# A change to a kernel

A Trainium2 kernel in raw Bass. Each change is traced through the code before it is run; then its result is given, and at the end why.

## The inputs

From the reference program:

~~~python
D_MODEL = 1024
BATCH = 1
SEQ = 512
DEPTH = 2
DEC_BATCH = 8
DEC_SEQ = 1
PAST_LEN = 1024
PAGE_SIZE = 128
DN_HEADS = 4
DN_DK = 128
DN_DV = 128
DN_CONV = 4
DN_CHUNK = 64
DA_HEADS = 4
DA_DH = 64
DA_DV = 2 * DA_DH
FFN_DIM = ((8 * D_MODEL // 3 + 127) // 128) * 128
PLE_DIM = 256
Q_BLOCK = 128
RMS_EPS = 1e-6
DN_QK = DN_HEADS * DN_DK
DN_V = DN_HEADS * DN_DV
DN_CONV_CH = 2 * DN_QK + DN_V
DA_QK = DA_HEADS * 2 * DA_DH
DA_V = DA_HEADS * DA_DV
IN_WIDTHS = (DN_CONV_CH, DN_V, DN_HEADS, DN_HEADS, DA_QK, DA_QK, DA_V, D_MODEL, D_MODEL)
D_IN = DN_CONV_CH + DN_V + 2 * DN_HEADS + 2 * DA_QK + DA_V + 2 * D_MODEL
kernel_name = "hybrid_deltanet_diffattn_macaron_step"
~~~

The reference program's inputs, by name, type and shape:

~~~text
x_prompt: float32 [1, 512, 1024]
x_sample: float32 [8, 1, 1024]
cache_k: float32 [2, 80, 128, 4, 128]
cache_v: float32 [2, 80, 128, 4, 128]
state_delta: float32 [2, 8, 4, 128, 128]
state_conv: float32 [2, 8, 3, 1536]
page_table: int32 [8, 8]
p_prompt: float32 [2, 1, 512, 256]
p_sample: float32 [2, 8, 1, 256]
norm_ffn1: float32 [2, 1024]
ffn1_w1: float32 [2, 1024, 2816]
ffn1_w3: float32 [2, 1024, 2816]
ffn1_w2: float32 [2, 2816, 1024]
norm_mix: float32 [2, 1024]
w_in: float32 [2, 1024, 5640]
dn_conv_w: float32 [2, 4, 1536]
dn_a_log: float32 [2, 4]
dn_dt_bias: float32 [2, 4]
dn_norm: float32 [2, 128]
da_lambda_q1: float32 [2, 64]
da_lambda_k1: float32 [2, 64]
da_lambda_q2: float32 [2, 64]
da_lambda_k2: float32 [2, 64]
da_norm: float32 [2, 128]
w_a: float32 [2, 512, 1024]
w_b: float32 [2, 512, 1024]
w_o: float32 [2, 1024, 1024]
norm_ffn2: float32 [2, 1024]
ffn2_w1: float32 [2, 1024, 2816]
ffn2_w3: float32 [2, 1024, 2816]
ffn2_w2: float32 [2, 2816, 1024]
norm_ple: float32 [2, 1024]
w_ple_gate: float32 [2, 1024, 1024]
w_ple: float32 [2, 256, 1024]
norm_final: float32 [1024]
~~~

## The kernel

This version passes the check below. Parts that the changes do not touch are left out, as marked.

~~~python
import math
from contextlib import ExitStack
import numpy as np
import concourse.bass as bass
from concourse import mybir
ALU = mybir.AluOpType
ACT = mybir.ActivationFunctionType
AXX = mybir.AxisListType.X
F32 = mybir.dt.float32
R32 = mybir.dt.float32r
I32 = mybir.dt.int32
P = 128
D = 1024
KD = D // P
SEQ = 512
NSEQ = 8
T = SEQ + NSEQ
HT = T // 2
DEPTH = 2
# ... lines 20 to 38 left out
NEG = -1.0e30
C_ID, C_ONE, C_SLOPE, C_LI, C_OML, C_EPS, C_FOLD, NCC = 0, 128, 256, 260, 262, 264, 266, 274
B_UP1, B_IN, B_GATE, B_O, B_UP2, B_PLE, NB = 0, 38, 52, 64, 68, 106, 112
# ... lines 42 to 105 left out
class Track:
    def __init__(self, sem, steps, iters, bias):
        self.sem, self.steps, self.iters, self.bias, self.count = sem, steps, iters, bias, 0
    def at(self, step, layer, i=0):
        n = len(self.steps)
        return layer * (self.iters * n) + i * n + (self.bias + self.steps.index(step) + 1)
    def on(self, step, layer):
        self.count = self.count + 1
        assert self.at(step, layer) == self.bias + self.count, (step, layer, self.count)
        return self.sem
    def begin(self, layer, i=0):
        n = len(self.steps)
        return layer * (self.iters * n) + i * n + self.bias
def hybrid_trunk(nc, A, O):
    ctx = ExitStack()
    with ctx:
        base = [(nc.sbuf_base + 31) // 32 * 32]
        def at(name, shape, dt, offset):
            return nc.alloc_sbuf_tensor_at(name, shape, dt, offset=offset)
# ... lines 125 to 139 left out
        CC = sb("CC", [P, NCC])
        R = sb("R", [P, T])
# ... lines 142 to 149 left out
        UHa, ULa = (at(n, [P, 4, 512], R32, ring_at + 8192 * k) for k, n in enumerate(("UHa", "ULa")))
# ... lines 151 to 158 left out
        wodd = (at("wodd", [P, 4, 512], F32, odd_at), at("wodd2", [P, 3, 512], F32, pt_at))
        PT = sb("PT", [P, 2, T])
        PTl = at("PTl", [P, 2, T], R32, pt_at)
        raw_at = top.at
# ... lines 163 to 168 stand in the diff
        tmp_at = top.at
        ta = sb("ta", [P, 2, T])
        tb_at = top.at
        tb = sb("tb", [P, 2, T])
        PTh = at("PTh", [P, 2, T], R32, top.at - size([P, 2, T]))
        g_at = top.at
        Gh = sb("Gh", [P, KF, T], R32)
# ... lines 176 to 181 stand in the diff
        GX = at("GX", [P, 4, HT], F32, g_at + 8 * T * 4)
        xt_at, pw_at = (gl_at + 16 * T * 4, gl_at), (gl_at + 8 * T * 4, g_at)
        XT = [at(f"XT{i}", [P, 2, 4, HT], R32, o) for i, o in enumerate(xt_at)]
        PWh, PWl = ([at(f"{n}{i}", [P, 4, 512], R32, o + k * 8192) for i, o in enumerate(pw_at)] for k, n in enumerate(("PWh", "PWl")))
        SS = [at(f"SS{i}", [P, 4, HT], F32, o) for i, o in enumerate((g_at + 4 * T * 4, g_at + 6 * T * 4, gl_at + 20 * T * 4))]
# ... lines 187 to 250 left out
        bias = [at(f"bias{n}", [P, SEQ], F32, o) for n, o in enumerate((h_at + 2 * T * 4, tmp_at))]
# ... lines 252 to 269 left out
        pu = at("pu", [P, KD, T], F32, gl_at)
        yr = Region(g_at)
        yT = yr.sb("yT", [P, KD, T])
        ps = ctx.enter_context(nc.psum_tensor("ps", [P, 8, 512], F32))
        ident = CC[:, C_ID:C_ID + P]
        ones = CC[:, C_ONE:C_ONE + P]
        eps = CC[:, C_EPS:C_EPS + 1]
        def sem(name):
            return ctx.enter_context(nc.semaphore(name))
# ... lines 279 to 281 left out
        FREE = 2
        raw_ready = [sem("raw_ready0"), sem("raw_ready1")]
        hi_done = sem("hi_done")
        split_done = sem("split_done")
# ... lines 286 to 294 left out
        sum_ready = sem("sum_ready")
        rt_ready = sem("rt_ready")
# ... lines 297 to 301 left out
        up_sum, up_hi, up_lo, up_form, up_copy = (sem(n) for n in ("up_sum", "up_hi", "up_lo", "up_form", "up_copy"))
# ... lines 303 to 305 left out
        NORMS = 4
        def stand(eng, name):
            eng.sem_inc(passed[name], 1)
        def pair(b):
            return ps[:, b:b + 2, 0:HT]
        def halves(t):
            return t.rearrange("p (a c) -> p a c", a=2)
        def track(name, steps, iters=1, bias=0):
            return Track(sem(name), steps.split(), iters, bias)
        levels = range(1, LV)
# ... lines 316 to 322 stand in the diff
        half_product, half_evac2, half_gate, half_x, half_sq, half_sum, half_root = (
            sem(n) for n in ("half_product", "half_evac2", "half_gate", "half_x", "half_sq", "half_sum", "half_root"))
        cv_ready = sem("cv_ready")
        cv_done = sem("cv_done")
# ... lines 327 to 374 left out
        def page_index(sp_, n):
            return sp_.value_load(pages[0:1, n:n + 1], min_val=0, max_val=A["cache_v"].shape[1] - 1)
# ... lines 377 to 384 left out
            eng.wait_ge(k_load[t % 4], (L * 8 + t // 4 + 1) * 64)
        def up_first(L, hid):
            return (2 * L + hid) * KF
        def plain(L, hid):
# ... lines 389 to 394 stand in the diff
        @block.sync
        def _(sp_):
            def load(L, n, p, src, cols=2048):
                sp_.wait_ge(split_done, L * NB + (n + 1))
                half = cols // 2
                for a0 in (0, half):
                    sp_.dma_start(raw[:, p, a0:a0 + half], src[:, a0:a0 + half]).then_inc(raw_ready[p], 16)
            def up_load(L, nb, up, n, q):
                sp_.dma_start(WF[n % 2][q][:, 0:3:2, :], up[L, n][:, 1024 * q:1024 * (q + 1)].rearrange("p (a c) -> p a c", a=2)
                              ).then_inc(raw_ready[n % 2], 16)
            def ffn(L, nb, up, down, hid):
                for n in range(0 if L or hid else 1, KF):
                    if n == 1:
                        sp_.wait_ge(block_done, L * NB + nb + FREE)
                    else:
                        sp_.wait_ge(split_done, L * NB + nb + (n or 1) + 1)
                    for q in range(2):
                        up_load(L, nb, up, n, q)
                for n in range(2 * KD):
                    sp_.wait_ge(split_done, L * NB + nb + KF + (n if n > 1 else 0) + 1)
                    if n == 1:
                        sp_.wait_ge(up_sum, 3 * formed(L, hid, KF - 1) + 1)
                    for a0 in (0, 11 * P // 2):
                        sp_.dma_start(rawd[n % 2][:, a0:a0 + 11 * P // 2], down[L, n][:, a0:a0 + 11 * P // 2]
                                      ).then_inc(raw_ready[n % 2], 16)
                    if hid and n == 1:
                        sp_.wait_ge(split_done, L * NB + nb + KF + FREE)
                        sp_.dma_start(PT[:, :, :], A["p"][L]).then_inc(p_load, 16)
            def seq(L, n0, n1):
                for n in range(n0, n1):
                    load(L, n, n % 2, A["w_in"][L, n - B_IN])
            def state_load(L, b):
                sp_.dma_start(st[b][:, :, :], A["state_delta"][L, 4 * b:4 * b + 4].rearrange("s h k v -> k s h v")
                              ).then_inc(st_load[b], 16)
            def state_store(L, b):
                sp_.wait_ge(s_dve.sem, s_dve.at(f"o{b}3", L))
                sp_.dma_start(O["delta_sample"][L, 4 * b:4 * b + 4].rearrange("s h k v -> k s h v"), st[b][:, :, :]
                              ).then_inc(st_out[b], 16)
# ... lines 433 to 441 stand in the diff
            sp_.dma_start(lrow[:, :], A["par"][:, G_LAM:NG]).then_inc(late_loads, 16)
            sp_.dma_start(pages[:, :], A["page_table"].rearrange("(o s) g -> o (s g)", o=1)).then_inc(late_loads, 16)
            for L in range(DEPTH):
                ffn(L, 0, A["ffn1_up"], A["ffn1_down"], 0)
                seq(L, B_IN, B_IN + 2)
                sp_.wait_ge(evac, L * NE + (FREE + 30))
                sp_.dma_start(CM[:, :], A["const_mix"]).then_inc(cm_load, 16)
                sp_.dma_start(scin[:, :, :], A["state_conv"][L]).then_inc(sc_load, 16)
                sp_.dma_start(wba[:, :, :], A["w_ba"][L]).then_inc(ba_load, 16)
# ... lines 451 to 455 left out
                if L == 0:
                    sp_.wait_ge(late_loads, 32)
# ... lines 458 to 461 left out
                sp_.wait_ge(evac, L * NE + 42 + FREE)
                sp_.dma_start(O["kv"][L], U[:, U_K:U_K + 2 * H, :]).then_inc(kv_out, 16)
                sp_.wait_ge(block_done, L * NB + (B_GATE - 1 + FREE))
                for t in range(2):
                    cache_pages(sp_, A["cache_k"], L, t, known)
                sp_.wait_ge(split_done, L * NB + (B_GATE - 1 + FREE))
                state_load(L, 1)
                sp_.wait_ge(block_done, L * NB + (B_GATE + FREE))
                state_load(L, 0)
                for t in range(2, 4):
                    cache_pages(sp_, A["cache_k"], L, t, known)
                for t in range(4, 16):
                    sp_.wait_ge(q_pe.sem, q_pe.at(f"k{t - 4}", L))
                    cache_pages(sp_, A["cache_k"], L, t, known)
                    if t == 15:
                        state_store(L, 0)
                for t in range(16, 32):
                    sp_.wait_ge(q_pe.sem, q_pe.at(f"k{t - 4}" if t < 20 else f"v{t - 20}", L))
                    cache_pages(sp_, A["cache_v"], L, t, known)
                    if t == 19:
                        state_store(L, 1)
                    if t == 23:
                        for b in range(2):
                            sp_.wait_ge(st_out[b], L * 16 + 16)
                        load(L, B_GATE, 0, A["w_gate"][L, 0])
# ... lines 487 to 491 left out
                load(L, B_GATE + 1, 1, A["w_gate"][L, 1])
                sp_.wait_ge(a_pe.sem, a_pe.at("out3", L))
                for n in range(2, 8):
                    load(L, B_GATE + n, n % 2, A["w_gate"][L, n])
                for n in range(4):
                    load(L, B_GATE + 8 + n, n % 2, A["w_ab"][L, n])
                for n in range(4):
                    load(L, B_O + n, n % 2, A["w_o"][L, n])
                ffn(L, B_UP2, A["ffn2_up"], A["ffn2_down"], 1)
                for n in range(2):
                    load(L, B_PLE + n, n, A["w_ple"][L, n], cols=1024)
                for n in range(4):
                    load(L, B_PLE + 2 + n, n % 2, A["w_ple_gate"][L, n])
# ... lines 505 to 519 left out
        def part(b):
            return slice(CH * b, CH * (b + 1))
        def cell(x, h):
            return slice((2 * x + h // 2) * CH, (2 * x + h // 2 + 1) * CH)
        def turn(h):
            return 2 * (h % 2) + h // 2
        def wide(y, h):
            return slice((2 * y + h // 2) * P, (2 * y + h // 2 + 1) * P)
# ... lines 528 to 540 left out
        def _(pe):
            def product(slot, cols, ks, ms, rh, rl, bank, starts=True, stops=True, before=None, k0=0, at=0, done=block_done):
                for k in range(ks):
                    if before:
                        before(k)
                    for m in range(ms):
                        o = at + k * cols + m * P
                        h, l = whi[:, slot, o:o + P], wlo[:, slot, o:o + P]
                        for n, (w, x) in enumerate(((h, rh), (h, rl), (l, rh))):
                            for c in range(2):
                                last = nc.tensor.matmul(ps[:, bank + 2 * m + c, 0:HT], w,
                                                        x[:, k0 + k, c * HT:(c + 1) * HT],
# ... lines 553 to 555 left out
            def split_ready(L, n):
                pe.wait_ge(split_done, L * NB + n + (FREE + 1))
            def banks_ready(L, u):
                pe.wait_ge(evac, L * NE + u + 1)
            def h_wait(L, nj):
                def wait(k):
                    pe.wait_ge(h_ready, L * NHS + (FREE + KD * (nj // 2) + k + 1))
                    if k == KD - 1:
                        norm_sum(L, nj)
                return wait
            def block8(L, n, u, p, nj, k=KD, rh=Hh, rl=Hl, before=None, k0=0):
                split_ready(L, n)
                banks_ready(L, u)
                if p == 1 and nj is not None:
                    pe.wait_ge(rt_ready, L * NORMS + (nj + 1))
                product(p, 256, k, 2, rh, rl, 4 * p, before=before, k0=k0)
            def block_low(L, n, u, i, mid=None):
                split_ready(L, n)
                for m in range(2):
# ... lines 575 to 579 left out
                    elif i:
                        pe.wait_ge(evac, L * NE + u + FREE)
                    for k in range(KD):
# ... lines 583 to 586 left out
                        for t, (w, x) in enumerate(((h, Hh), (h, Hl), (l, Hh))):
                            for c in range(2):
                                last = nc.tensor.matmul(ps[:, 2 * m + c, 0:HT], w, x[:, k, c * HT:(c + 1) * HT],
                                                        start=k == 0 and t == 0, stop=k == KD - 1 and t == 2)
                    last.then_inc(block_done if m else half_done, 1)
                    if m == 0 and mid:
                        mid()
            def norm_sum(L, nj):
# ... lines 595 to 600 stand in the diff
                last.then_inc(sum_ready, 1)
            def first_pair(L, n, u, nj):
                block8(L, n, u, 0, nj, before=h_wait(L, nj))
                block8(L, n + 1, u + 1, 1, nj)
            WH = [UHa[:, 0, :], UHa[:, 1, :], UHa[:, 3, :], UHa[:, 2, :], UHb[:, 2, :], UHb[:, 0, :], UHb[:, 1, :]]
            WL = [ULa[:, 0, :], ULa[:, 1, :], ULa[:, 3, :], ULa[:, 2, :], ULb[:, 2, :], ULb[:, 0, :], ULb[:, 1, :]]
# ... lines 607 to 609 left out
            def up_waits(L, nb, ub, hid, n, f):
                g, s = up_first(L, hid), formed(L, hid, 0)
                if f == 0:
                    pe.wait_ge(up_lo, 2 * n + (2 * g + 1))
                    pe.wait_ge(evac, L * NE + n + (ub + 1))
# ... lines 615 to 617 left out
                elif f == 4:
                    pe.wait_ge(split_done, n + (L * NB + nb + FREE + 1))
# ... lines 620 to 622 left out
            def up_product(p, f):
                for i in range(4):
                    w = slice(i * P, (i + 1) * P)
                    for t, (a, x) in enumerate(((WH[f], XH[f]), (WH[f], XL[f]), (WL[f], XH[f]))):
                        last = nc.tensor.matmul(ps[:, 4 * p + BANK[f], 0:HT], a[:, w], x[:, i, :],
# ... lines 628 to 630 left out
            def up_block(L, nb, ub, hid, n, p, before=None):
                for f in range(7):
                    up_waits(L, nb, ub, hid, n, f)
                    if before and f == 1:
                        before()
                    up_product(p, f)
# ... lines 637 to 646 stand in the diff
                    else:
                        xs = [(XT[hid][:, 0], XT[hid][:, 1]), (XR[:, 0], XR[:, 3])]
                    if before:
                        before(k)
                    for m, q in ((0, odd), (1, 3 - odd)):
                        for t in range(3):
                            a = l if t == 2 else h
                            for c in range(2):
                                x = xs[c][t == 1]
                                last = nc.tensor.matmul(ps[:, 4 * p + 2 * m + c, 0:HT], a[:, q, w], x[:, i, :],
                                                        start=k == 0 and t == 0, stop=k == KD - 1 and t == 2)
                        if k == KD - 1:
                            last.then_inc(block_done if m else up_form, 1 if m else 6)
            def ffn(L, nb, ub, nj, hid):
                x = 2 * L + hid
                np = plain(L, hid)
                def raw_part(k):
# ... lines 664 to 675 stand in the diff
                        up_block(L, nb, ub, hid, 2 * i + p, p)
                low = L * 2 * KF + hid * KF + FREE
                def eleventh(k):
                    if k == 10:
                        pe.wait_ge(gl_done, low + 11)
                for q in range(2):
                    for hf in range(2):
                        for j in range(4):
                            split_ready(L, nb + KF + 8 * q + 4 * hf + j)
                            if hf == 0:
                                pe.wait_ge(evac, L * NE + FREE + ub + (KF + j + 1 if q else KF - 1 + j // 2))
                            pe.wait_ge(gl_done, low + (KF if q or hf else 10))
                            product(j % 2, P, 11, 1, Gh, Gl, 2 * j, starts=hf == 0, stops=hf == 1, k0=11 * hf,
                                    before=eleventh if q + hf + j == 0 else None)
            def tr(out, in_, rows=P):
                return nc.tensor.transpose(out, in_, CC[0:rows, C_ID:C_ID + rows])
# ... lines 692 to 697 stand in the diff
                with pe.Fori(1, 3) as i:
                    for p in range(2):
                        block8(L, 38 + 2 * i + p, 30 + 2 * i + p, p, 1)
                def l2_sum(i, p):
# ... lines 702 to 706 left out
                    for c in range(2):
                        last = nc.tensor.matmul(ps[:, 4 + c, 0:HT], ones, tb[:, p, c * HT:(c + 1) * HT],
# ... lines 709 to 713 left out
                pe.wait_ge(evac, L * NE + (37 + FREE))
                for k in range(KD // 4):
                    for c in range(2):
                        for g in range(4):
                            last = nc.tensor.matmul(ps[32 * g:32 * g + 32, 4 + c, 0:HT], wbg[:, 4 * k + g, :],
                                                    X[:, 4 * k + g, c * HT:(c + 1) * HT], start=k == 0, stop=k == KD // 4 - 1)
# ... lines 720 to 873 left out
                def probs():
# ... lines 875 to 878 left out
                    nc.tensor.matmul(ps[:, 7, 256:288], ones, Co[:, :], start=True, stop=True).then_inc(q_pe.on("p", L), 1)
# ... lines 880 to 1061 left out
                def head_sum(k):
# ... lines 1063 to 1067 left out
                    for c in range(2):
                        last = nc.tensor.matmul(ps[:, 4 + 2 * (k % 2) + c, 0:HT], ones, tb[:, k % 2, c * HT:(c + 1) * HT],
# ... lines 1070 to 1078 left out
                pe.wait_ge(evac, L * NE + (52 + FREE))
# ... lines 1080 to 1098 left out
                def ple_sum(k):
                    if k == 5:
                        banks_ready(L, 99)
                        norm_sum(L, 3)
                for i in range(4):
                    split_ready(L, B_PLE + 2 + i)
                    banks_ready(L, 98 + i)
                    if i == 1:
                        pe.wait_ge(rt_ready, L * NORMS + 4)
# ... lines 1108 to 1113 left out
            for c in range(2):
                for k in range(KD):
                    o = k * 256 + P
                    h, l = whi[:, 1, o:o + P], wlo[:, 1, o:o + P]
                    for n, (w, x) in enumerate(((h, Hh), (h, Hl), (l, Hh))):
                        last = nc.tensor.matmul(ps[:, 6 + c, 0:HT], w, x[:, k, c * HT:(c + 1) * HT],
                                                start=k == 0 and n == 0, stop=k == KD - 1 and n == 2)
                last.then_inc(half_product, 1)
            for c in range(2):
                pe.wait_ge(half_evac2, c + 1)
                pe.wait_ge(acc_ready, DEPTH * NH - 1)
                nc.tensor.matmul(ps[:, 6 + c, 0:HT], ones, accu[:, c * HT:(c + 1) * HT], start=True, stop=False)
                pe.wait_ge(half_sq, c + 1)
                nc.tensor.matmul(ps[:, 6 + c, 0:HT], ones, ta[:, 1, c * HT:(c + 1) * HT], start=False, stop=True
                                 ).then_inc(half_sum, 1)
        def split_chunk_act(act, L, nj, m, par, ready):
# ... lines 1130 to 1132 left out
            nc.scalar.activation(col(Hh, m), Xc(m), ACT.Copy, scale=gain(L, nj, m)).then_inc(hh_ready, 1)
        def split_chunk_dve(dve, L, nj, m, par):
# ... lines 1135 to 1138 left out
            nc.vector.scalar_tensor_tensor(out=col(Hl, m), in0=Xc(m), scalar=gain(L, nj, m), in1=col(Hh, m).bitcast(F32),
                                           op0=ALU.mult, op1=ALU.subtract).then_inc(h_ready, 1)
# ... lines 1141 to 1146 left out
        def gain(L, nj, m):
            return gains[:, bass.ds((L * NORMS + nj) * KD + m, 1)]
        def raw_act(act, L, nj, hid, m):
            i = m // 2
            if m % 2:
                nx = nc.scalar.activation(XR[:, 1:3, i, :], halves(X[:, m, :]), ACT.Copy, scale=gain(L, nj, m))
            else:
                nc.scalar.activation(XT[hid][:, 0, i, :], X[:, m, 0:HT], ACT.Copy, scale=gain(L, nj, m))
                nx = nc.scalar.activation(XR[:, 0, i, :], X[:, m, HT:T], ACT.Copy, scale=gain(L, nj, m))
            nx.then_inc(hx_hraw, 1)
        def raw_dve(dve, L, nj, hid, m):
            i = m // 2
            dve.wait_ge(hx_hraw, 8 * (2 * L + hid) + m + 1)
            def less(out, x, hi):
                return nc.vector.scalar_tensor_tensor(out=out, in0=x, scalar=gain(L, nj, m), in1=hi.bitcast(F32),
                                                      op0=ALU.mult, op1=ALU.subtract)
            if m % 2:
                nx = less(XR[:, 4:6, i, :], halves(X[:, m, :]), XR[:, 1:3, i, :])
            else:
                less(XT[hid][:, 1, i, :], X[:, m, 0:HT], XT[hid][:, 0, i, :])
                nx = less(XR[:, 3, i, :], X[:, m, HT:T], XR[:, 0, i, :])
            nx.then_inc(hx_raw, 1)
        def square_act(act, L, nj, m):
            if m > 1:
                act.wait_ge(acc_ready, L * NH + KD * nj + m - 1)
            nc.scalar.activation(ta[:, m % 2, :], X[:, m, :], ACT.Square).then_inc(sq_ready, 1)
        def square_dve(dve, L, nj, m):
            dve.wait_ge(sq_ready, L * NH + KD * nj + m + 1)
            nc.vector.tensor_tensor(accu[:, :], accu[:, :], ta[:, m % 2, :], ALU.add).then_inc(acc_ready, 1)
            dve.drain()
        def staged(L, hid, i):
            return SS[i][:, :, :] if L and not hid and i < 3 else HS0[:, 4:8, i, :]
        def form_scaled(act, L, nj, hid, i):
            if i:
                act.wait_ge(hx_sum, 4 * (2 * L + hid) + i)
            for q in range(2):
                nx = nc.scalar.activation(GX[:, 2 * q:2 * q + 2, :], halves(X[:, 2 * i + q, :]), ACT.Copy,
                                          scale=gain(L, nj, 2 * i + q))
            nx.then_inc(hx_gain, 1)
        def form_sums(dve, L, hid, i):
# ... lines 1187 to 1189 left out
            V.tensor_tensor(s[:, 0:2, :], GX[:, 1:3, :], GX[:, 0:1, :].broadcast_to([P, 2, HT]), ALU.subtract)
            dve.drain()
            V.scalar_tensor_tensor(out=s[:, 2, :], in0=s[:, 1, :], scalar=-1.0, in1=GX[:, 1, :], op0=ALU.mult, op1=ALU.subtract)
            dve.drain()
            V.scalar_tensor_tensor(out=s[:, 3, :], in0=GX[:, 3, :], scalar=-1.0, in1=s[:, 2, :], op0=ALU.mult, op1=ALU.subtract
                                   ).then_inc(hx_sum, 1)
        def form_high(act, L, hid, i):
            act.wait_ge(hx_sum, 4 * (2 * L + hid) + i + 1)
            nc.scalar.activation(HS[:, 0:4, i, :], staged(L, hid, i), ACT.Copy).then_inc(hx_hsum, 1)
        def form_low(dve, L, hid, i):
            dve.wait_ge(hx_hsum, 4 * (2 * L + hid) + i + 1)
            dve.drain()
            nc.vector.tensor_tensor(HS[:, 4:8, i, :], staged(L, hid, i), HS[:, 0:4, i, :].bitcast(F32), ALU.subtract
                                    ).then_inc(hx_all, 1)
        @block.scalar
        def _(act):
            def A_(out, in_, func, **kw):
                return nc.scalar.activation(out, in_, func, **kw)
            def hi(L, n, p, i_half, cols=2048):
                act.wait_ge(block_done, L * NB + n + 1)
                act.wait_ge(raw_ready[p], L * (NB // 2 * 32) + i_half * 32 + 32)
# ... lines 1211 to 1226 stand in the diff
                elif g == 2:
                    act.wait_ge(block_done, L * NB + nb + n - 1 + FREE + 1)
                else:
                    act.wait_ge(up_form, 6 * (up_first(L, hid) + n - 1) + 2 * g + 2)
                act.wait_ge(up_sum, 3 * formed(L, hid, n) + g + 1)
                w = WF[n % 2]
                if g == 2:
                    A_(UHb[:, :, :], w[1][:, :, :], ACT.Copy).then_inc(hi_done, 1)
                else:
                    A_(UHa[:, 2 * g:2 * g + 2, :], w[0][:, 2 * g:2 * g + 2, :], ACT.Copy).then_inc(up_hi, 1)
            def up_out(L, hid, n, f):
# ... lines 1238 to 1241 left out
                to, bank = {0: (ps[:, 4 * p + 1, 0:HT], 2), 1: (tb[:, p, A1], 3), 2: (tb[:, p, A0], 2), 4: (ps[:, 4 * p, 0:HT], 2)}[f]
                A_(to, ps[:, 4 * p + bank, 0:HT], ACT.Copy).then_inc(up_copy, 1)
# ... lines 1244 to 1246 left out
            def gate_high(L, hid, n):
                act.wait_ge(g_ready, up_first(L, hid) + n + 1)
                A_(Gh[:, n, :], G0[:, n, :], ACT.Copy).then_inc(gh_done, 1)
            def down_high(L, n, s, cols=11 * P):
                act.wait_ge(block_done, L * NB + n + 1)
                act.wait_ge(raw_ready[s % 2], (L * NB + n) // 2 * 32 + 32)
                A_(whi[:, s % 2, 0:cols], rawd[s % 2][:, :], ACT.Copy).then_inc(hi_done, 1)
            def ffn(L, nb, ub, nj, hid):
                np = plain(L, hid)
                def next_high(n, g):
                    if n < np:
                        plain_high(L, nb, hid, n, g)
                    elif n < KF:
                        up_high(L, nb, hid, n, g)
                for n in range(KF):
                    if n >= np:
                        up_high(L, nb, hid, n, 2)
                        if n == 1:
                            act.wait_ge(rt_ready, L * NORMS + (nj + 1))
# ... lines 1266 to 1294 left out
                for s in range(2 * KD):
                    if hid and s == 14:
                        act.wait_ge(p_load, L * 16 + 16)
                        A_(PTh[:, :, :], PT[:, :, :], ACT.Copy).then_inc(p_act.sem, 1)
# ... lines 1299 to 1302 left out
                    if s % 8 > 3:
                        m = s // 8 * 4 + s % 4
                        split_chunk_act(act, L, nj + 1, m, m % 2, x_ready(L, ub + KF + m))
                hi(L, nb + KF + 17, 1, nb // 2 + 19, cols=1024 if hid else 2048)
                if hid:
# ... lines 1308 to 1324 stand in the diff
            act.wait_ge(start_dve, 1)
            A_(lsum[:, :], lsum[:, :], ACT.Exp).then_inc(start_act, 1)
            for L in range(DEPTH):
                ffn(L, 0, 0, 0, 0)
# ... lines 1329 to 1338 left out
                for k in range(KD):
                    last = A_(wbg[:, k, :], wba[:, k, :], ACT.Copy, scale=gain(L, 1, k))
# ... lines 1341 to 1346 left out
                def l2_root(i, p):
# ... lines 1348 to 1350 left out
                    A_(halves(ta[:, p, :]), pair(4), ACT.Sqrt, bias=eps).then_inc(l_act.sem, 1)
# ... lines 1352 to 1364 left out
                A_(sp[:, :, :], sp[:, :, :], ACT.Exp, scale=-1.0)
                act.drain()
                A_(sp[:, :, :], sp[:, :, :], ACT.Ln, bias=1.0).then_inc(t_act.on("softplus", L), 1)
# ... lines 1368 to 1395 left out
                def values(p):
                    act.wait_ge(d_pe.sem, d_pe.at(f"vt{p}", L))
                    A_(Vt[:, p, :], ps[:, 1 + 2 * (p % 2), :], ACT.Copy).then_inc(d_act.on(f"vt{p}", L), 1)
                def first(G):
                    act.wait_ge(d_pe.sem, d_pe.at(f"u0{G}", L))
                    A_(Ui[:, G, :], ps[:, UB[G], :], ACT.Copy).then_inc(d_act.on(f"u0{G}", L), 1)
                def level_w(l, G):
                    act.wait_ge(d_pe.sem, d_pe.at(f"w{l}{G}", L))
                    A_(W[:, G, :], ps[:, WB[G], :], ACT.Copy).then_inc(d_act.on(f"w{l}{G}", L), 1)
                def level_u(l, G):
                    act.wait_ge(d_pe.sem, d_pe.at(f"u{l}{G}", L))
                    A_(Ui[:, G, :], ps[:, UB[G], :], ACT.Copy).then_inc(d_act.on(f"u{l}{G}", L), 1)
                def att_tok(h):
# ... lines 1409 to 1411 left out
                    A_(vtok[:, h % 2, :], ps[:, 6, :], ACT.Copy).then_inc(a_act.on(f"vt{h}", L), 1)
                def att_exp(h, q):
                    n = (q + 1) * P
                    act.wait_ge(a_dve.sem, a_dve.at(f"max{h}{q}", L))
                    for m in range(2):
                        last = A_(sc[:, q % 2, m, 0:n], sc[:, q % 2, m, 0:n], ACT.Exp, scale=SCALE, bias=nm[:, q % 2, m:m + 1],
                                  accum_out=sm[:, q % 2, m:m + 1])
                    last.then_inc(a_act.on(f"exp{h}{q}", L), 1)
                def att_tr(h, q):
                    act.wait_ge(a_pe.sem, a_pe.at(f"at{h}{q}", L))
                    A_(aT[:, 0:q + 1, q * P:(q + 1) * P], ps[:, 6, 0:(q + 1) * P].rearrange("p (t c) -> p t c", c=P), ACT.Copy
                       ).then_inc(a_act.on(f"at{h}{q}", L), 1)
                def att_out(h):
                    act.wait_ge(a_pe.sem, a_pe.at(f"out{h}", L))
                    A_(U[:, U_Q + h, 0:SEQ], ps[:, 7, :], ACT.Copy).then_inc(a_act.on(f"out{h}", L), 1)
                def scan_copy(n):
                    act.wait_ge(d_pe.sem, d_pe.at(f"c{n}", L))
                    A_(Vt[:, 0, n % 2 * 256:(n % 2 + 1) * 256], ps[:, 1 + n % 2, 256:512], ACT.Copy).then_inc(d_act.on(f"c{n}", L), 1)
                def scan_out(p):
                    act.wait_ge(d_pe.sem, d_pe.at(f"o{p}", L))
                    A_(U[:, 8:12, p * P:(p + 1) * P].rearrange("p h (y t) -> p h y t", y=2),
                       ps[:, 7, :].rearrange("p (y h t) -> p h y t", y=2, h=H), ACT.Copy).then_inc(d_act.on(f"o{p}", L), 1)
                def normal(m):
                    A_(Hh[:, m, :], X[:, m, :], ACT.Copy, scale=gain(L, 1, m)).then_inc(hg_done, 1)
# ... lines 1436 to 1445 left out
                first(0)
                first(1)
                for l in levels:
                    level_w(l, 0)
                    level_w(l, 1)
                    if l == LV - 1:
                        act.wait_ge(q_dve.sem, q_dve.at("max", L))
                        A_(Es[:, :], Es[:, :], ACT.Exp, scale=SCALE, bias=nms[:, 0:1], accum_out=ls[:, 0:1])
                        A_(eo[:, :], own[:, :], ACT.Exp, scale=SCALE, bias=nms[:, 0:1]).then_inc(q_act.on("exp", L), 1)
# ... lines 1455 to 1481 left out
                A_(Osb[:, :], ps[:, 3, :], ACT.Copy).then_inc(q_act.on("os", L), 1)
# ... lines 1483 to 1494 left out
                def head_root(k):
# ... lines 1496 to 1498 left out
                    A_(halves(ta[:, k % 2, :]), pair(4 + 2 * (k % 2)), ACT.Sqrt, scale=1.0 / P, bias=eps).then_inc(n_act.on(f"rt{k}", L), 1)
                def head_high(k):
                    act.wait_ge(n_dve.sem, n_dve.at(f"y{k}", L))
                    A_(Yh[:, k, :], U[:, 8 + k if k < 4 else U_Q + k - 4, :], ACT.Copy).then_inc(n_act.on(f"yh{k}", L), 1)
                head_square(0)
                for j in range(8):
# ... lines 1505 to 1508 left out
                    act.wait_ge(evac, L * NE + (44 + j) + (FREE + 1))
# ... lines 1510 to 1512 left out
                for i in range(4):
                    hi(L, B_GATE + 10 + i, i % 2, 31 + i // 2)
                    act.wait_ge(g_dve.sem, g_dve.at(f"m{i}", L))
                    A_(Mh[:, 2 * i:2 * i + 2, :], sg[:, 0, 2 * i:2 * i + 2, :], ACT.Copy).then_inc(g_act.on(f"h{i}", L), 1)
                for i in range(4):
# ... lines 1518 to 1522 left out
                    for m in (2 * i, 2 * i + 1):
                        square_act(act, L, 2, m)
# ... lines 1525 to 1527 left out
                    if i == 2:
                        for q in range(2):
                            plain_high(L, B_UP2, 1, 0, q)
                ffn(L, B_UP2, 64, 2, 1)
                for i in range(3):
                    if i < 2:
                        hi(L, B_PLE + 4 + i, i % 2, B_PLE // 2 + 2 + i // 2)
                    act.wait_ge(evac, L * NE + (98 + i) + (FREE + 1))
# ... lines 1536 to 1547 left out
                if L + 1 < DEPTH:
                    raw_act(act, L + 1, 0, 0, 6)
                    for q in range(2):
                        plain_high(L + 1, 0, 0, 0, q)
                    act.wait_ge(evac, L * NE + 101 + (FREE + 1))
# ... lines 1553 to 1556 left out
            def gate_half(c):
                act.wait_ge(half_evac2, c + 1)
                A_(pg[:, 1, 1, c * HT:(c + 1) * HT], pg[:, 1, 1, c * HT:(c + 1) * HT], ACT.Sigmoid).then_inc(half_gate, 1)
            def square_half(c):
                act.wait_ge(half_x, c + 1)
                A_(ta[:, 1, c * HT:(c + 1) * HT], X[:, KD - 1, c * HT:(c + 1) * HT], ACT.Square).then_inc(half_sq, 1)
            def root_half(c):
                act.wait_ge(half_sum, c + 1)
                A_(R[:, c * HT:(c + 1) * HT], ps[:, 6 + c, 0:HT], ACT.Sqrt, scale=1.0 / D, bias=eps).then_inc(half_root, 1)
# ... lines 1566 to 1573 left out
        def _(pool):
            for s_, v in ((split_done, FREE), (block_done, FREE), (evac, FREE), (h_ready, FREE), (gl_done, FREE), (cv_done, 2)):
                pool.sem_inc(s_, v)
            def lo(L, n, p, cols=2048):
                pool.wait_ge(hi_done, L * NB + n + 1)
                nc.gpsimd.tensor_tensor(wlo[:, p, 0:cols], raw[:, p, 0:cols], whi[:, p, 0:cols].bitcast(F32), ALU.subtract
                                        ).then_inc(split_done, 1)
# ... lines 1581 to 1584 left out
            def gate_low(L, hid, n):
                pool.wait_ge(gh_done, up_first(L, hid) + n + 1)
                nc.gpsimd.tensor_tensor(Gl[:, n, :], G0[:, n, :], Gh[:, n, :].bitcast(F32), ALU.subtract
# ... lines 1588 to 1591 left out
            for L in range(DEPTH):
                ffn(L, 0, 0)
                pool.wait_ge(split_done, L * NB + (46 + FREE))
# ... lines 1595 to 1625 left out
                for h in range(H):
# ... lines 1627 to 1632 left out
                    nc.gpsimd.tensor_scalar(bias[h % 2][:, :], CM[:, M_DIST:M_DIST + SEQ], CC[:, C_SLOPE + h:C_SLOPE + h + 1], None, ALU.mult
# ... lines 1634 to 1636 left out
        def _(dve):
            V = nc.vector
            def TT(out, a_, b_, op):
                return V.tensor_tensor(out, a_, b_, op)
            def done(L, n):
                dve.wait_ge(block_done, L * NB + n + (FREE + 1))
            def lo(L, n, p, cols=2048):
                dve.wait_ge(hi_done, L * NB + n + 1)
                TT(wlo[:, p, 0:cols], raw[:, p, 0:cols], whi[:, p, 0:cols].bitcast(F32), ALU.subtract).then_inc(split_done, 1)
            def norm_rec(L, nj):
                dve.wait_ge(rt_ready, L * NORMS + (nj + 1))
                V.reciprocal(R[:, :], R[:, :])
                dve.drain()
            def up_low(L, nb, hid, n, g):
                w = WF[n % 2]
                if g == 2:
                    dve.wait_ge(hi_done, L * NB + nb + n + 1)
                    TT(ULb[:, :, :], w[1][:, :, :], UHb[:, :, :].bitcast(F32), ALU.subtract).then_inc(split_done, 1)
                else:
                    dve.wait_ge(up_hi, 2 * (up_first(L, hid) + n) + g + 1)
# ... lines 1657 to 1669 stand in the diff
                dve.wait_ge(raw_ready[n % 2], (L * NB + nb + n) // 2 * 32 + 32)
                TT(w[:, 1, :], w[:, 0, :], v[:, 2, :], ALU.add).then_inc(up_sum, 1)
                dve.drain()
                TT(w[:, 3, :], w[:, 1, :], v[:, 0, :], ALU.add).then_inc(up_sum, 1)
# ... lines 1674 to 1676 left out
            def up_u(L, nb, hid, n):
                done(L, nb + n)
                TT(halves(ta[:, n % 2, :]), pair(4 * (n % 2)), halves(R[:, :]), ALU.mult).then_inc(ta_ready, 1)
# ... lines 1680 to 1690 left out
            def down_low(L, n, s):
                dve.wait_ge(hi_done, L * NB + n + 1)
                TT(wlo[:, s % 2, 0:11 * P], rawd[s % 2][:, :], whi[:, s % 2, 0:11 * P].bitcast(F32), ALU.subtract).then_inc(split_done, 1)
            def ffn(L, nb, ub, nj, hid):
                np = plain(L, hid)
                def next_low(n, g):
                    if n < np:
                        plain_low(L, nb, hid, n, g)
# ... lines 1699 to 1728 left out
                for s in range(2 * KD):
                    m = s // 8 * 4 + s % 4
                    if hid and s == 14:
                        dve.wait_ge(p_act.sem, p_act.at("hi", L))
                        TT(PTl[:, :, :], PT[:, :, :], PTh[:, :, :].bitcast(F32), ALU.subtract).then_inc(p_dve.sem, 1)
                    if s % 8 > 3:
                        done(L, nb + KF + s)
                        TT(halves(dt[:, :]), pair(2 * (s % 4)), halves(R[:, :]), ALU.mult)
# ... lines 1737 to 1747 left out
                    norm_rec(L, nj + 1)
            def to_u(L, n, c, p):
                done(L, n)
# ... lines 1751 to 1765 stand in the diff
            TT(lpr[:, :], lrow[:, 0:4 * HD], lrow[:, 4 * HD:8 * HD], ALU.mult)
            dve.drain()
            V.reduce_sum(lsum[:, :], lpr[:, :].rearrange("p (a c) -> p a c", c=HD), AXX).then_inc(start_dve, 1)
            dve.wait_ge(start_act, 1)
            TT(bcast[:, 0:2], lsum[:, 0:2], lsum[:, 2:4], ALU.subtract)
            dve.drain()
            TT(bcast[:, 0:2], bcast[:, 0:2], CC[:, C_LI:C_LI + 2], ALU.add)
            for L in range(DEPTH):
# ... lines 1774 to 1798 left out
                def low_u(i):
                    u = U_Q + 2 * i if i < 6 else U_Z + 2 * (i - 6)
                    for m in range(2):
# ... lines 1802 to 1805 left out
                        TT(halves(U[:, u + m, :]), pair(2 * m), halves(R[:, :]), ALU.mult).then_inc(evac if m else half_evac, 1)
# ... lines 1807 to 1833 left out
                TT(halves(BA[:, :]), ps[:, 4:6, 0:HT], halves(R[:, :]), ALU.mult).then_inc(t_dve.on("ba", L), 1)
# ... lines 1835 to 1859 left out
                TT(kdx[:, :, :], ps[:, 7, 16:32].rearrange("p (c h) -> p c h", h=H), gcs[:, :, :], ALU.subtract
# ... lines 1861 to 1919 left out
                def state_new(b):
# ... lines 1921 to 1937 left out
                    TT(u3[:, 1, :, :], ucol[:, :, :], u3[:, 0, :, :], ALU.subtract).then_inc(s_dve.on(f"u{b}", L), 1)
# ... lines 1939 to 1996 left out
                def att_max(h, q):
# ... lines 1998 to 2005 left out
                    for m in range(2):
                        V.tensor_tensor_reduce(out=sc[:, q % 2, m, 0:n], in0=bias[h % 2][:, SEQ - n:SEQ], in1=ps[:, 4 + m, 0:n],
                                               scale=1.0, scalar=NEG, op0=ALU.add, op1=ALU.max, accum_out=mx[:, q % 2, m:m + 1])
# ... lines 2009 to 2112 left out
                dve.wait_ge(split_done, L * NB + (B_GATE + FREE))
                lo(L, B_GATE, 0)
                for m in range(KD):
# ... lines 2116 to 2118 left out
                    V.scalar_tensor_tensor(out=Hl[:, m, :], in0=X[:, m, :], scalar=gain(L, 1, m), in1=Hh[:, m, :].bitcast(F32),
                                           op0=ALU.mult, op1=ALU.subtract).then_inc(hl_done, 1)
# ... lines 2121 to 2149 left out
                def head_low(k):
                    y = U[:, 8 + k if k < 4 else U_Q + k - 4, :]
                    dve.wait_ge(n_act.sem, n_act.at(f"yh{k}", L))
                    TT(Yl[:, k, :], y, Yh[:, k, :].bitcast(F32), ALU.subtract).then_inc(n_dve.on(f"yl{k}", L), 1)
# ... lines 2154 to 2212 left out
                def square_sum(m):
                    dve.wait_ge(sq_ready, L * NH + KD * 4 + m + 1)
                    TT(accu[:, :], accu[:, :], ta[:, m % 2, :], ALU.add).then_inc(acc_ready, 1)
# ... lines 2216 to 2235 left out
                TT(halves(pg[:, 1, 0, :]), pair(4), halves(R[:, :]), ALU.mult).then_inc(pg_ready, 1)
# ... lines 2237 to 2241 left out
                if L + 1 < DEPTH:
# ... lines 2243 to 2246 left out
                    TT(halves(pg[:, 1, 1, :]), pair(6), halves(R[:, :]), ALU.mult).then_inc(evac, 1)
# ... lines 2248 to 2253 left out
            for c in range(2):
                t = slice(c * HT, (c + 1) * HT)
                dve.wait_ge(half_product, c + 1)
                TT(pg[:, 1, 1, t], ps[:, 6 + c, 0:HT], R[:, t], ALU.mult).then_inc(half_evac2, 1)
# ... lines 2258 to 2283 left out
def layout(a):
# ... lines 2285 to 2293 left out
    whole = np.broadcast_to(both.reshape(1, 2 * DEPTH, H), (P, 2 * DEPTH, H))
# ... lines 2295 to 2341 left out
~~~

## The check

Each version is built for the chip and then run in the instruction-level simulator with its race detector on. The run must end, and the outputs must be finite and agree with the reference within bounds. A version can fail by a data race, a semaphore race, a deadlock, NaN or inf, wrong values, a read of memory that it has not written, or a refusal by the build. The simulator fills memory that was never written with NaN and refuses most reads of bytes that still belong to an earlier tile.

## Change 1, to the kernel above

~~~diff
--- before.py
+++ after.py
@@ -163,6 +163,7 @@
         raw = sb("raw", [P, 2, 2048])
         even_at = pt_at + 6144
         weven = (at("weven", [P, 4, 512], F32, even_at), at("weven2", [P, 3, 512], F32, even_at + 8192))
+        whole = at("whole", [P, 7, 512], F32, even_at)
         assert even_at + 14336 <= top.at
         WF = (weven, wodd)
         rawd = (at("rawd0", [P, 11 * P], F32, even_at), at("rawd1", [P, 11 * P], F32, raw_at + 8192))
@@ -176,6 +177,7 @@
         gl_at = top.at
         Gl = sb("Gl", [P, KF, T], R32)
         G0 = at("G0", [P, KF, T], F32, gl_at)
+        warm = at("warm", [P, HT], F32, gl_at + 20 * T * 4)
         accu = at("accu", [P, T], F32, tb_at + T * 4)
         XR = at("XR", [P, 6, 4, HT], R32, g_at + GE * T * 4)
         HS, HS0 = (at(n, [P, 8, 4, HT], d, h_at) for n, d in (("HS", R32), ("HS0", F32)))
@@ -316,7 +318,8 @@
         PAGES_HELD = [s * NPAGE + h * 4 + g for h in range(2) for s in range(NSEQ) if h or s > 3 for g in range(4)]
         EARLY = {9: (0,), 10: (1,), 12: (2,), 13: (3,), 15: (4, 5)}
         VALUES = (1, 1, 1, 2, 1, 0, 1, 2, 1, 0, 1, 2, 0, 0, 0, 1, 1, 1)
-        loads, late_loads, par_load = sem("loads"), sem("late_loads"), sem("par_load")
+        loads, late_loads, par_load, w_load, warm_ready = (
+            sem(n) for n in ("loads", "late_loads", "par_load", "w_load", "warm_ready"))
         x_load = [sem(f"x_load{n}") for n in range(4)]
         start_dve, start_act = sem("start_dve"), sem("start_act")
         y_ready = sem("y_ready")
@@ -389,6 +392,13 @@
             return 1 if L or hid else 5
         def formed(L, hid, n):
             return sum(KF - plain(*f) for f in ((0, 0), (0, 1), (1, 0))[:2 * L + hid]) + n - plain(L, hid)
+        def plain_parts(hid, n, q, w):
+            if n:
+                return WF[n % 2][q][:, 0:3:2, :], (UHa if w == 0 else ULa)[:, 2 * q:2 * q + 2, :] if n % 2 else (
+                    PWh[hid] if w == 0 else PWl[hid])[:, 2 * q:2 * q + 2, :]
+            s = (slice(0, 7, 6), slice(2, 5, 2))[q]
+            d = (slice(0, 4, 3), slice(1, 3))[q]
+            return whole[:, s, :], (PWh[hid] if w == 0 else PWl[hid])[:, d, :]
         def half_t(c):
             return slice(c * HT, (c + 1) * HT)
         A0, A1 = half_t(1), half_t(0)
@@ -433,9 +443,11 @@
             def x_in(n):
                 sp_.dma_start(X[:, 2 * n:2 * n + 2, :], A["x"][:, 2 * n:2 * n + 2, :]).then_inc(x_load[n], 16)
             sp_.dma_start(par[:, :], A["par"][:, 0:G_LAM]).then_inc(par_load, 16)
-            up_load(0, 0, A["ffn1_up"], 0, 0)
+            first = A["ffn1_up"][0, 0].rearrange("p (a c) -> p a c", a=4)
+            sp_.dma_start(whole[:, 0:7:6, :], first[:, 0:4:3, :]).then_inc(w_load, 16)
             x_in(0)
-            up_load(0, 0, A["ffn1_up"], 0, 1)
+            for q in range(1, 3):
+                sp_.dma_start(whole[:, 2 * q, :], first[:, q, :]).then_inc(raw_ready[0], 16)
             for n in range(1, 4):
                 x_in(n)
             sp_.dma_start(CC[:, :], A["const_core"]).then_inc(loads, 16)
@@ -595,6 +607,11 @@
                 if L == 0 and nj == 0:
                     pe.wait_ge(loads, 16)
                 pe.wait_ge(acc_ready, L * NH + KD * (nj + 1))
+                if L == 0 and nj == 0:
+                    for b, t in ((0, slice(0, 252)), (1, slice(252, 504)), (2, slice(504, T))):
+                        last = nc.tensor.matmul(ps[:, b, HT:HT + t.stop - t.start], ones, accu[:, t], start=True, stop=True)
+                    last.then_inc(sum_ready, 1)
+                    return
                 bank, a = (6, acc) if nj % 2 else (4, accu)
                 for c in range(2):
                     last = nc.tensor.matmul(ps[:, bank + c, 0:HT], ones, a[:, c * HT:(c + 1) * HT], start=True, stop=True)
@@ -637,10 +654,11 @@
             def up_plain(L, nb, ub, hid, n, h, l, before=None):
                 p = n % 2
                 pe.wait_ge(up_lo, 2 * n + (2 * up_first(L, hid) + 2))
-                pe.wait_ge(split_done, n + (L * NB + nb + FREE + 1))
                 pe.wait_ge(evac, L * NE + n + (ub + 1))
                 for k in range(KD):
                     i, odd = divmod(k, 2)
+                    if k == (0 if n else 1):
+                        pe.wait_ge(split_done, n + (L * NB + nb + FREE + 1))
                     w = slice(i * P, (i + 1) * P)
                     if odd:
                         xs = [(XR[:, 1], XR[:, 4]), (XR[:, 2], XR[:, 5])]
@@ -664,12 +682,14 @@
                     pe.wait_ge(hx_raw, 8 * x + k + 1)
                 def all_forms():
                     pe.wait_ge(hx_all, 4 * x + 4)
+                def late_norm(k):
+                    if k == 4:
+                        norm_sum(L, nj)
                 up_plain(L, nb, ub, hid, 0, PWh[hid], PWl[hid], raw_part)
-                norm_sum(L, nj)
-                if np > 1:
-                    pe.wait_ge(rt_ready, L * NORMS + (nj + 1))
-                    for n in range(1, np):
-                        up_plain(L, nb, ub, hid, n, *((UHa, ULa) if n % 2 else (PWh[hid], PWl[hid])))
+                if np == 1:
+                    norm_sum(L, nj)
+                for n in range(1, np):
+                    up_plain(L, nb, ub, hid, n, *((UHa, ULa) if n % 2 else (PWh[hid], PWl[hid])), late_norm if n == 1 else None)
                 up_block(L, nb, ub, hid, np, 1, all_forms)
                 with pe.Fori((np + 1) // 2, KF // 2) as i:
                     for p in range(2):
@@ -692,6 +712,9 @@
             def turned(b, where, in_, rows=P):
                 out = ps[part(b), where[0], where[1]]
                 return nc.tensor.matmul(out, in_, CC[0:rows, C_ID:C_ID + rows], start=True, stop=True)
+            pe.wait_ge(warm_ready, 1)
+            for n in range(7):
+                nc.tensor.matmul(ps[:, 7, 0:HT], warm[:, 0:P], warm[:, :], start=True, stop=True)
             for L in range(DEPTH):
                 ffn(L, 0, 0, 0, 0)
                 first_pair(L, 38, 30, 1)
@@ -1211,16 +1234,22 @@
                 A_(whi[:, p, 0:cols], raw[:, p, 0:cols], ACT.Copy).then_inc(hi_done, 1)
             def norm_root(L, nj):
                 act.wait_ge(sum_ready, L * NORMS + (nj + 1))
+                if L == 0 and nj == 0:
+                    A_(R[:, 0:504].rearrange("p (a c) -> p a c", a=2), ps[:, 0:2, HT:512], ACT.Sqrt, scale=1.0 / D, bias=eps)
+                    A_(R[:, 504:T], ps[:, 2, HT:HT + 16], ACT.Sqrt, scale=1.0 / D, bias=eps).then_inc(rt_ready, 1)
+                    return
                 A_(halves(R[:, :]), pair(6 if nj % 2 else 4), ACT.Sqrt, scale=1.0 / D, bias=eps).then_inc(rt_ready, 1)
             def x_ready(L, u):
                 return lambda: act.wait_ge(evac, L * NE + u + (FREE + 1))
             def plain_high(L, nb, hid, n, q):
-                w = WF[n % 2][q]
-                to = UHa if n % 2 else PWh[hid]
-                act.wait_ge(raw_ready[n % 2], (L * NB + nb + n) // 2 * 32 + 32)
+                w, to = plain_parts(hid, n, q, 0)
+                if L or hid or n or q:
+                    act.wait_ge(raw_ready[n % 2], (L * NB + nb + n) // 2 * 32 + 32)
+                else:
+                    act.wait_ge(w_load, 16)
                 if n > 1:
                     act.wait_ge(block_done, L * NB + nb + n + 1)
-                A_(to[:, 2 * q:2 * q + 2, :], w[:, 0:3:2, :], ACT.Copy).then_inc(hi_done if q else up_hi, 1 if q else 2)
+                A_(to, w, ACT.Copy).then_inc(hi_done if q else up_hi, 1 if q else 2)
             def up_high(L, nb, hid, n, g):
                 if n == plain(L, hid):
                     act.wait_ge(block_done, L * NB + nb + (2 if n == 1 else n + 1))
@@ -1308,17 +1337,16 @@
                     for p in range(2):
                         hi(L, B_PLE + 2 + p, p, B_PLE // 2 + 1)
                 norm_root(L, nj + 1)
+            plain_high(0, 0, 0, 0, 0)
             for i in range(4):
                 act.wait_ge(x_load[i], 16)
                 if i == 0:
                     act.wait_ge(par_load, 16)
                 for m in (2 * i, 2 * i + 1):
                     raw_act(act, 0, 0, 0, m)
-                    if m < 2:
-                        plain_high(0, 0, 0, 0, m)
-                    else:
-                        square_act(act, 0, 0, m - 2)
-            for m in (KD - 2, KD - 1):
+                    if m == 0:
+                        plain_high(0, 0, 0, 0, 1)
+            for m in range(KD):
                 square_act(act, 0, 0, m)
             act.wait_ge(loads, 16)
             A_(bcast[:, 2:2 + DEPTH * NV], bcast[:, 2:2 + DEPTH * NV], ACT.Exp)
@@ -1657,13 +1685,12 @@
                     TT(ULa[:, 2 * g:2 * g + 2, :], w[0][:, 2 * g:2 * g + 2, :], UHa[:, 2 * g:2 * g + 2, :].bitcast(F32), ALU.subtract
                        ).then_inc(up_lo, 1)
             def plain_low(L, nb, hid, n, q):
-                w = WF[n % 2][q]
-                h, l = (UHa, ULa) if n % 2 else (PWh[hid], PWl[hid])
+                (w, h), (w, l) = plain_parts(hid, n, q, 0), plain_parts(hid, n, q, 1)
                 if q:
                     dve.wait_ge(hi_done, L * NB + nb + n + 1)
                 else:
                     dve.wait_ge(up_hi, 2 * (up_first(L, hid) + n) + 2)
-                TT(l[:, 2 * q:2 * q + 2, :], w[:, 0:3:2, :], h[:, 2 * q:2 * q + 2, :].bitcast(F32), ALU.subtract
+                TT(l, w, h.bitcast(F32), ALU.subtract
                    ).then_inc(split_done if q else up_lo, 1 if q else 2)
             def up_sums(L, nb, hid, n):
                 w, v = WF[n % 2]
@@ -1751,15 +1778,15 @@
                 for q in range(2):
                     last = TT(halves(col(U, c + q)), pair(4 * p + 2 * q), halves(R[:, :]), ALU.mult)
                 last.then_inc(evac, 1)
+            V.memset(warm[:, :], 0.0).then_inc(warm_ready, 1)
             V.memset(accu[:, :], 0.0)
+            plain_low(0, 0, 0, 0, 0)
+            for m in range(KD):
+                raw_dve(dve, 0, 0, 0, m)
+                if m == 0:
+                    plain_low(0, 0, 0, 0, 1)
             dve.drain()
             for m in range(KD):
-                raw_dve(dve, 0, 0, 0, m)
-                if m < 2:
-                    plain_low(0, 0, 0, 0, m)
-                else:
-                    square_dve(dve, 0, 0, m - 2)
-            for m in (KD - 2, KD - 1):
                 square_dve(dve, 0, 0, m)
             dve.wait_ge(loads, 16)
             dve.wait_ge(late_loads, 32)
~~~

### Trace

1. Hunks in order.
 - `whole` [P,7,512] at `even_at`.
 - `warm` [P,260] at `gl_at + 20*T*4`.
 - Semaphores `w_load` and `warm_ready`.
 - `plain_parts` picks source and destination slots.
 - Sync: the first weight goes in three DMAs, one on `w_load` and two on `raw_ready[0]`.
 - `norm_sum` for L=0, nj=0: three matmuls, banks 0, 1 and 2 from column 260.
 - `up_plain`: the `split_done` wait moves to k==1 for n=0.
 - `ffn` on PE: the sum moves into n=1 at k==4, and the `rt_ready` wait goes.
 - Seven warm matmuls into bank 7.
 - `norm_root` reads the new columns; `plain_high` and `plain_low` use `plain_parts`.
 - The ACT and DVE prologues are reordered: raw parts first, squares last.

2. Layout of `whole`. One slot is 2048 bytes, so 7 slots take 14336, the amount already asserted. Slots 0..3 are `weven`, and slots 4..6 are `weven2` at +8192. The old loads put parts 0,1 in `weven` slots 0,2 and parts 2,3 in `weven2` slots 0,2, which are `whole` slots 0,2,4,6. The new DMAs put `first[:, 0:4:3, :]`, parts 0 and 3, in slots 0 and 6, and q=1,2 put parts 1,2 in slots 2,4. The placement is identical, so the unchanged `up_load` used for later n=0 blocks also fits.

3. Does `plain_parts` route each part home? For n=0, q=0 it gives slots 0,6 to destination 0,3; q=1 gives slots 2,4 to 1,2. So part i lands in `PWh[:, i]`. For n=1..4 it gives the former slices: the return is a tuple whose second item is the conditional, UHa/ULa when odd and PW when even. ACT output and DVE operands stay in SBUF as [P,2,512] views of equal shape.

4. Which parts does PE use at k=0? `((0, odd), (1, 3 - odd))` gives parts 0 and 3 for even k and 1 and 2 for odd k. At n=0, k=0 needs `up_lo >= 2`, and `plain_low` q=0 adds 2 after writing PWl 0,3; that in turn waited for `up_hi >= 2`. At k=1 PE waits `split_done >= 3`, FREE 2 plus the q=1 increment. For n=1 the condition is k==0, where part 3 belongs to q=1 and the wait (4) comes before it. ACT and DVE writes to parts 1,2 are disjoint from what k=0 reads.

5. Load counts. `w_load` receives exactly 16 and ACT waits 16. `raw_ready[0]` receives 2*16=32 and q=1 waits 32, the full sum, so no partial DMA count is trusted. The n=2 load on the same buffer waits `split_done` 3, after both DVE reads and the ACT reads they followed. For L or hid nonzero, q=0 waits the full `raw_ready` total, so taking slot 6 early is covered.

6. Prologue order. ACT: high q0, `x_load[0]`, `par_load`, raw 0, high q1, raw 1..7, squares 0..7. DVE: memsets, low q0, raw 0, low q1, raw 1..7, drain, sums 0..7. `raw_dve` m waits `hx_hraw >= m+1`, and ACT produces it in that order. `square_act` m=2 waits `acc_ready >= 1`, which DVE gives after `sq_ready >= 1`; m=7 waits 6. No circle is present. The drain stands between the `accu` memset and its first addition. The x and gain reads on DVE follow ACT's waits through `hx_hraw`.

7. `warm`. DVE writes all 260 columns and then increments `warm_ready`; PE waits 1 and reads `warm[:, 0:P]` and the whole. These are fp32 operands in SBUF with output 260 wide, inside bank 7. Overlap: XT[0] spans chunks 16..20 exclusive of 20 (8*260*4 = 4*2080), and PW[0] ends at 16384 bytes. G0 chunk 20 is written only after much later `block_done` values. Bank 7 is next used by n=1 on PE itself with start=True, in order. None of the printed early code reads that bank.

8. The moved sum. 260+252=512 fills banks 0 and 1; 16 columns go to bank 2. Does start=True spoil block 0? The PSUM page of the Trainium skill says it clears bits over the bank and not data. Block 0 in banks 0..3 closed before n=1 began, and the open group is in banks 4..7. DVE cannot multiply pair(0) until R exists, and `norm_rec` waits `rt_ready`. Block n=2 on banks 0..3 waits `evac >= 3`, which DVE raises after using R, hence after ACT's two root reads. The removed `rt_ready` wait guarded banks 4,5, no longer used by this sum.

9. Root shapes: `R[:, 0:504]` as [P,2,252] against `ps[:, 0:2, HT:512]` as [P,2,252], then 16 against 16. The increment is on the second; ACT is a strict FIFO and DVE waits for it. Token 252 is `R[:,252]`, from bank 1 column 260, matching slice(252,504).

10. Can the later sum deadlock? PE now needs `split_done >= 4` (block 1's low part) before it issues the sum. If ACT ran `norm_root` before high part 1, or DVE ran `norm_rec` before low part 1, each would wait for the other. Those places in both `ffn` bodies are left out (1266 to 1294, 1699 to 1728), so the order is not shown. The visible `next_high` and `next_low` helpers feed the next block during the current one. For np=1 the sum keeps its old place before `up_block`.

11. Different slots at the layer change. PWl[0] slot 3 covers bytes 14336..16384 of `gl_at`, and `pu` chunk 7 covers 14560..16640. Slot 3 is now written by low q=0, not q=1. If DVE ran q=0 before its last read of `pu` chunk 7 and q=1 after, values would break. The DVE lines there (2243 to 2246 and 2248 to 2253) are left out. ACT's q=0 and q=1 stand together, and PWh only touches `pu` chunks 0..3. Nothing printed shows a split on DVE. PWl[1], at `g_at + 8192`, lies in the bytes of `yT`.

12. Weighing. No printed line gives a fault. The riskiest new access is the sum into banks 0..2 while block 0's result is still unread; it closes with `norm_rec` behind `rt_ready` and PE's `evac` wait for n=2. What remains open is the left-out order of steps 10 (deadlock) and 11 (wrong values). The forecast is that the version passes, with those two as the residual risk.

Verdict before the run: it passes the check (chance of passing: 69 in 100).

### Result

The version read memory that it had not written, or went out of bounds.

~~~text
RuntimeError: Attempt to read data for sbuf tensor whole_73 (id: 30) accessed memory that's potentially conflicting with
  - weven_71 (line 124, 
~~~

## Trying a fix

The message says that a read through `whole_73` met bytes held by `weven_71`; it is cut after "line 124, ". Step 2 compared addresses only. The opening DMAs write `whole`, so the first read by `plain_high` is sound. Block n=0 of every later pass is loaded by `up_load` through `WF[0]`, that is `weven` and `weven2`, while the changed `plain_parts` makes ACT and DVE read slots 0,6 and 2,4 through `whole`. The bytes are right but still belong to `weven`. The n=0 loads have to write the tensor that is read. Reading through `WF` would not do: slots 0 and 6 lie in different tensors, and the old split would put part 3 behind the wait that PE now reaches at k=1. Slots 4*q and 4*q+2 keep every address. Blocks n>0 still load and read `WF`.

~~~diff
--- before.py
+++ after.py
@@ -411,5 +411,6 @@
                     sp_.dma_start(raw[:, p, a0:a0 + half], src[:, a0:a0 + half]).then_inc(raw_ready[p], 16)
             def up_load(L, nb, up, n, q):
-                sp_.dma_start(WF[n % 2][q][:, 0:3:2, :], up[L, n][:, 1024 * q:1024 * (q + 1)].rearrange("p (a c) -> p a c", a=2)
+                dst = WF[n % 2][q][:, 0:3:2, :] if n else whole[:, 4 * q:4 * q + 3:2, :]
+                sp_.dma_start(dst, up[L, n][:, 1024 * q:1024 * (q + 1)].rearrange("p (a c) -> p a c", a=2)
                               ).then_inc(raw_ready[n % 2], 16)
             def ffn(L, nb, up, down, hid):
~~~

Every read of `whole` now follows a write through `whole`: q=0 fills slots 0,2 and q=1 slots 4,6, the same bytes as before. The count of 32 on `raw_ready[0]` is unchanged, and no space is added. Block n=2 writes `weven` again before it is read. The remaining risk is a second fault hidden so far, in the left-out DVE order around `yT` and `pu` of step 11. Chance of passing: 76 in 100.

The patched version passed the check.

The run bears out that loading the later n=0 blocks through `whole` is enough; it was not run on a chip. Addresses, waits and counts stay, so the patch only quiets the check, and gives up no overlap or part of the change. The forecast's "`yT` and `pu` of step 11" is wrong for `pu`: PW[0] starts at `gl_at + 8 * T * 4`, where `pu` ends. The doubt about the left-out DVE order was a guess.

## Why change 1 failed

The deciding rule is the checker's, stated in the check: most reads of bytes under one name while they still belong to another tensor are refused. Before the change loader and readers both used `WF[n % 2][q]`. A chip would read the right weights in the failing version too: the bytes match, and for hid=1 in layer 0 both readers follow the wait for 68 // 2 * 32 + 32 = 1120, which covers both DMAs (not run).

The trace in hindsight. Step 2 went wrong. It found the addresses equal and concluded "so the unchanged `up_load` used for later n=0 blocks also fits". Step 5 returned to the later blocks ("For L or hid nonzero, q=0 waits the full `raw_ready` total, so taking slot 6 early is covered") and again settled only timing. The printed code was enough: `WF = (weven, wodd)`, the `range(0 if L or hid else 1, KF)` that sends n=0 through `up_load` on every pass but the first, and `return whole[:, s, :]` for the read. So step 12's "No printed line gives a fault" is false too.

Steps 10 and 11 left a deadlock and an overwrite open; the patched version touches neither order and passed, so neither fault showed in the simulator. The offsets given for PW[0] were also wrong: it covers bytes 16640 to 33024 of `gl_at`. Step 7's end at 16384 is false, though `warm` at 41600 is still clear of it, and step 11's overlap of PWh[0] and PWl[0] with `pu`, which ends at 16640, does not exist.

To carry over. When a change adds an overlapping tensor name and moves a read to it, list every writer of those bytes on every pass of the loops, not only the first load, and check that the last write to them before each read goes through the name that is read; equal addresses and full waits do not satisfy this simulator.
